# A change to a kernel

A Trainium2 kernel in raw Bass. Each change is traced through the code before it is run; then its result is given, and at the end why.

## The inputs

From the reference program:

~~~python
D_MODEL = 1024
BATCH = 1
SEQ = 2048
DEPTH = 1
EXPAND = 2
D_MIX = EXPAND * D_MODEL
D_CONV = D_MIX // 2
D_GMLP = D_MIX - D_CONV
CONV_GROUPS = 8
CONV_GROUP_DIM = D_CONV // CONV_GROUPS
GMLP_HEADS = 8
GMLP_HEAD_DIM = D_GMLP // GMLP_HEADS
CONV_WIDTH = 31
CONV_HALF = CONV_WIDTH // 2
CHUNK = 128
EPS = 1e-6
D_IN = 3 * D_CONV + 3 * D_GMLP
SPLITS = (D_CONV, 2 * D_CONV, 3 * D_CONV, 3 * D_CONV + D_GMLP, 3 * D_CONV + 2 * D_GMLP)
_first_inputs = first_inputs
_narrow_inputs = first_inputs
D_MIX_2 = D_MODEL
HYENA_WIDTH = D_MIX_2 // 2
POOL_WIDTH = D_MIX_2 - HYENA_WIDTH
HYENA_ORDER = 2
N_DIRECTIONS = 2
SHORT_CONV = 3
FILTER_EMB = 33
FILTER_BANDS = (FILTER_EMB - 1) // 2
FILTER_HIDDEN = 64
FAST_DECAY_PCT = 0.3
SLOW_DECAY_PCT = 1.5
DECAY_TARGET = 1e-2
POOL_WINDOWS = (2, 4, 8, 16)
POOL_GROUP = POOL_WIDTH // len(POOL_WINDOWS)
HYENA_IN = (HYENA_ORDER + 1) * HYENA_WIDTH
PROJ_WIDTH = HYENA_IN + HYENA_WIDTH + 2 * POOL_WIDTH
GRID_W = 64
ATT_HEADS = 8
def setup_inputs(seed=0):
    out = dict(first_inputs(seed))
    for name, value in second_inputs(seed + 1).items():
        if name != "x":
            out[name + "_2"] = value
    for name, value in third_inputs(seed + 2).items():
        if name != "x":
            out[name + "_3"] = value
    return out
def setup_inputs(seed=0):
    import zlib
    import numpy as np
    out = dict(_drawn_inputs(seed))
    spreads = {}
    factors = {'b_out_3': 8.0}
    for name, (base, spread) in spreads.items():
        noise = np.random.default_rng([zlib.crc32(name.encode()), seed]).standard_normal(out[name].shape)
        drawn = base * np.exp(spread * noise) if base else spread * noise
        out[name] = __import__('jax').numpy.asarray(drawn.astype(out[name].dtype))
    for name, factor in factors.items():
        out[name] = (out[name] * factor).astype(out[name].dtype)
    return out
~~~

## The kernel

This version passes the check below. Parts that the changes do not touch are left out, as marked.

~~~python
import math
from contextlib import ExitStack
import numpy as np
import concourse.bass as bass
from concourse import mybir
F32 = mybir.dt.float32
F32R = mybir.dt.float32r
ACT = mybir.ActivationFunctionType
ALU = mybir.AluOpType
AXX = mybir.AxisListType.X
S_LEN = 2048
D = 1024
# ... lines 13 to 19 left out
        self.c, self.sem, self.step, self.n, self.at = c, sem, step, n, {}
    def up(self, ev):
        self.n[0] += self.step
        if self.c.counting:
            assert ev not in self.at, ev
            self.at[ev] = self.n[0]
        assert self.at[ev] == self.n[0], ev
        return self.sem, self.step
# ... lines 28 to 32 left out
        return self.sem, max(self.at.values(), default=0)
class Count:
    def wait_ge(self, sem, value):
        return self
    def then_inc(self, sem, value):
        return self
# ... lines 39 to 45 left out
        self.c, self.banks = c, banks
        self.restart()
        self.bank, self.before = {}, {}
# ... lines 49 to 53 left out
        self.before[key] = self.held.get(b)
        self.held[b] = key
        self.bank[key] = b
# ... lines 57 to 59 left out
def make_context(nc, ctx, A):
    c = K()
    c.nc, c.A, c.counting = nc, A, True
# ... lines 63 to 78 left out
    c.banks = Banks(c, c.P)
# ... lines 80 to 85 left out
    def view(name, off, *dims, r=False):
        n = 1
        for d in dims:
            n *= d
        assert off + n <= c.NF, (name, off, dims)
        v = nc.alloc_sbuf_tensor_at(name, [128, n], F32R if r else F32, offset=base + 4 * off, align_bytes=4)[:, :]
        if len(dims) == 2:
            return v.rearrange("p (a b) -> p a b", b=dims[1])
        if len(dims) == 3:
            return v.rearrange("p (a b c) -> p a b c", b=dims[1], c=dims[2])
        return v
    c.view = view
    c.ident = view("ident", take(128), 128)
# ... lines 99 to 101 left out
    c.pcol = view("pcol", take(512), 4, 128)
    c.base = c.top
    c.R0 = 1330
    c.R1 = c.R0 + 16384
    c.R2 = c.R0 + 32768
    c.HH = [view(f"hh{tb}", c.R0 + 8192 * tb, 8, 512, r=True) for tb in range(4)]
    c.HL = [view(f"hl{tb}", c.R0 + 8192 * tb + 4096, 8, 512, r=True) for tb in range(4)]
# ... lines 109 to 113 left out
    c.by_act, c.by_dve = sig("bank_read_by_act"), sig("bank_read_by_dve")
# ... lines 115 to 123 left out
    return c.by_act[key] if key in c.by_act.at else c.by_dve[key]
def take_bank(e, c, key, banks=None):
    banks = banks or c.banks
    p = banks.take(key)
    before = banks.before[key]
    if before is not None:
        e.wait_ge(*emptied(c, before))
    return p
# ... lines 132 to 134 left out
class Stream:
# ... lines 136 to 139 left out
        self.todo, at = [], 0
# ... lines 141 to 144 left out
    def load(self, e, n):
        c = self.c
        if n >= len(self.tiles):
            return
        if n >= 2:
            e.wait_ge(*c.w_lo[self.blk, n - 2])
        dram, col = self.tiles[n]
        e.dma_start(self.raw[:, n % 2, :].rearrange("p (k n) -> p k n", k=8),
                    dram[:, col:col + 128].rearrange("(k p) n -> p k n", p=128)).then_inc(*c.w_raw[n % 2].up((self.blk, n)))
# ... lines 154 to 156 left out
    def high(self, e, n):
        c = self.c
        e.wait_ge(*c.w_raw[n % 2][self.blk, n])
        e.activation(self.H[:, n % self.ring, 0:1024], self.raw[:, n % 2, :], ACT.Copy).then_inc(*c.w_hi.up((self.blk, n)))
# ... lines 161 to 165 left out
    def cols(self, e, p, n, tb, pieces=range(8)):
# ... lines 167 to 173 left out
    def rows(self, e, out, n, i):
        c, s = self.c, n % self.ring
        tb, j = i // 4, (i % 4) * 128
# ... lines 177 to 184 left out
def out_half(e, c, p, KT, yh, yl, WO, h, before=None):
# ... lines 186 to 197 left out
def transform_constants():
# ... lines 199 to 217 left out
    wa = np.zeros((128, 2, 128))
    wb = np.zeros((128, 2, 128))
    for e in range(2):
        wa[e::2, e, :] = wk[:64]
        wb[:, e, e::2] = wai
    k["k_wa"] = wa.reshape(128, 256)
# ... lines 224 to 228 left out
    for b in range(32):
        for q in range(2):
            j = 2 * b + q
            re, im = slice(64 * q, 64 * q + 32), slice(64 * q + 32, 64 * q + 64)
            if j:
                th = TWO_PI * ((n2 * (j + 128 * k2)) % 4096) / 4096
                cs, sn = np.cos(th), np.sin(th)
                wx[re, b, 0, q], wx[im, b, 0, q] = cs, sn
                wx[re, b, 1, q], wx[im, b, 1, q] = -sn, cs
                wi[0, q, :, b, q, 0, :], wi[1, q, :, b, q, 0, :] = cs.T, -sn.T
                wi[0, q, :, b, q, 1, :], wi[1, q, :, b, q, 1, :] = sn.T, cs.T
# ... lines 240 to 256 left out
    L = S_LEN
# ... lines 258 to 264 left out
    tb = np.stack([2048 - n - 32 * i for n in range(32)])
# ... lines 266 to 273 left out
    for g, w in enumerate((2, 4, 8, 16)):
# ... lines 275 to 282 left out
def window_constants():
    win = np.zeros((2, 4, 16, 3, 32), np.float32)
    rwin = np.zeros((2, 4, 16, 12), np.float32)
    for pat, (q0, k0) in enumerate(((0, 0), (16, 8), (48, 32))):
# ... lines 287 to 297 left out
PROWS1 = [("c", 8), ("norm_g", 8), ("conv_b", 8), ("conv_ln_g", 8), ("conv_ln_b", 8), ("pre_norm_g_2", 8),
          ("conv_b_2", 12), ("pool_scale_2", 4), ("norm_h_g_2", 4), ("norm_p_g_2", 4), ("conv_w_2", 36)]
PROWS2 = [("b_in_3", 36), ("hg_norm_gain_3", 4), ("lb_fwd_logits_3", 8), ("lb_bwd_logits_3", 8),
          ("b_ada", 24), ("sg_ln_g", 8), ("sg_ln_b", 8)]
def flat_rows(a):
    while len(a.shape) > 1:
        letters = " ".join("abcd"[:len(a.shape)])
        a = a.rearrange(f"{letters} -> ({letters})")
    return a.rearrange("(r p) -> r p", p=128)
def param_cols(c):
    cols = {}
    for tile, table in enumerate((PROWS1, PROWS2)):
        at = 0
        for name, n in table:
            cols[name] = (tile, at, n)
            at += n
    def col(name):
        t, a, n = cols[name]
        return c.pcol[:, t, a:a + n]
    def convw(j, ch):
        r = j * 8 + ch
        return c.pcol[:, 2 + r // 124, r % 124:r % 124 + 1]
    c.cols, c.col, c.convw = cols, col, convw
def b1_layout(c):
    L = c.b1 = K()
    R0, R2, view, take = c.R0, c.R2, c.view, c.take
    param_cols(c)
# ... lines 325 to 331 stand in the diff
    tiles = [(w_in, col * 128) for ch in range(8) for col in (8 + ch, ch, 16 + ch, 40 + ch, 24 + ch)] + \
            [(w_in, 4096 + g * 128) for g in range(8)]
    L.W = Stream(c, 1, R2, 4, tiles, lambda n: 2 if n > 40 and n % 2 else 1)
    L.srow = view("ada_row", R2 + 8192, 2048)
    L.grow, L.brow = view("gate_row_sb", R2 + 10240, 1024), view("gate_bias", R2 + 11264, 1024)
    L.tmp = view("ht_tmp", R2 + 6144, 4, 512)
    L.junk = view("b1_junk", R2 + 6144, 1024)
    L.praw = view("par_raw", R2 + 8192, 4, 128)
    o = R2 + 10240
    L.AP = [view("conv_in0", o, 2080), view("conv_in1", o + 2080, 2080)]
    L.CV = view("conv_acc", o + 4160, 2048)
    L.sgt = view("b1_sig", o + 6208, 2, 512)
    L.ost = view("b1_ost", o + 7232, 2, 512)
    L.bst = view("v_stats", take(384), 16, 24)
    L.mv, L.rs = view("v_mv", take(32), 16, 2), view("v_rs", take(16), 16)
    L.s2 = view("x1_ss", take(32), 2, 16)
    L.WO = view("wo1", R0, 16, 2048, r=True)
    L.woraw = view("wo1_raw", R2 + 12288, 4, 1024)
    L.LD = view("o1_ld", R2, 4, 1024)
    L.BT, L.wsT = view("sg_bias", R2 + 4096, 8, 128), view("w_s_t", R2 + 5120, 8, 128)
    L.fg, L.gate = view("final_g", R2 + 6144, 1024), view("gate_b", R2 + 7168, 1024)
    p = [R2 + 8192, R2 + 12288]
    L.yh = [view(f"o1_yh{q}", p[q], 2, 1024, r=True) for q in range(2)]
    L.yl = [view(f"o1_yl{q}", p[q] + 2048, 2, 1024, r=True) for q in range(2)]
    L.sq = [view(f"o1_sq{q}", p[q] + 1024, 1024) for q in range(2)]
    L.red = [view(f"o1_red{q}", p[q] + 3072, 256) for q in range(2)]
    L.mu = [view(f"o1_mu{q}", p[q] + 3328, 128) for q in range(2)]
    L.rsd = [view(f"o1_rsd{q}", p[q] + 3456, 128) for q in range(2)]
    L.X, L.CB = view("o1_x", R2 + 16384, 1024), [L.LD[:, 0, :], view("o1_conv", R2 + 17408, 1024)]
    L.T = [view(f"o1_t{q}", p[q], 1024) for q in range(2)] * 8
    L.T[15] = L.CB[1]
    L.sq0 = view("o1_sq_first", p[0] + 2048, 1024)
    L.GR = c.nc.dram_tensor("gate_row", (1024,), F32, kind="Internal").ap()
    L.VR = c.nc.dram_tensor("v_rows", (S_LEN, D), F32, kind="Internal").ap()
    L.slots, n = [], 0
    for ch in range(8):
        L.slots += [("w", n), ("w", n + 1)]
        for tb in range(4):
# ... lines 370 to 374 left out
        for tb in range(4):
# ... lines 376 to 381 left out
    L.conv, jobs = {}, []
    for at, s in enumerate(L.slots):
        many = {"glu": 4, "a": 4, "gate": 4, "bg": 2, "u": 2, "v": 6, "conv": 62}.get(s[0], 0)
        L.conv[at], jobs = jobs[:many], jobs[many:]
        if s[0] == "conv":
            jobs = [(s[1], h, j) for h in range(2) for j in range(31)]
    L.conv_rest = jobs
    L.ostr, L.sgr, L.sg_user = {}, {}, {}
# ... lines 390 to 397 left out
    L.ost_at = {n: s for s, n in L.ostr.items()}
    sig, dsig = c.sig, c.dsig
    L.par_zero, L.par_ld, L.par_tr = sig("par_zero"), dsig("par_ld"), sig("par_turned")
    L.x_ld = [dsig(f"x_ld{q}") for q in range(4)]
    L.ost_out = [dsig(f"b1_out{q}", L.x_ld[q]) for q in range(2)]
    L.wa_ld = [dsig(f"w_ada_ld{q}") for q in range(2)]
    L.brow_ld = dsig("gate_bias_ld")
    L.stat, L.scaled = sig("b1_row_stats"), sig("b1_rows_scaled")
    L.ada, L.ms_done = sig("ada_done"), sig("ada_shift_scale")
    L.gate_st = dsig("gate_row_st")
    L.pads = sig("conv_pads")
    L.conv_step = sig("conv_step")
    L.cv_out = [dsig(f"conv_out{h}") for h in range(2)]
    L.ws_ld = [dsig(f"w_scale_ld{q}", s) for q, s in enumerate(L.wa_ld + [L.brow_ld, L.gate_st])]
    L.bn = sig("v_stats_done")
    L.wo_ld = [dsig(f"wo_ld{r}") for r in range(4)]
    L.wo_hi, L.wo_lo_dve, L.wo_lo_pool = sig("wo_hi"), sig("wo_lo_dve"), sig("wo_lo_pool")
    c.wo_ld, c.wo_hi, c.wo_lo_dve, c.wo_lo_pool = L.wo_ld, L.wo_hi, L.wo_lo_dve, L.wo_lo_pool
    L.mv_done, L.o_ld, L.c_ld = sig("v_mean_var"), [dsig(f"o1_ld{q}") for q in range(4)], dsig("o1_const_ld")
    L.o_act, L.o_dve, L.o_pool, L.o_pe = sig("o1_act"), sig("o1_dve"), sig("o1_pool"), sig("o1_pe")
    L.x_in = [dsig(f"x_in{q}", s) for q, s in enumerate(L.cv_out + L.o_ld[2:4])]
    L.cv_ld = [L.o_ld[0], dsig("o1_conv_ld", L.brow_ld)]
    L.xin, L.x1_st = dsig("o1_x_ld"), dsig("x1_st")
def b1_sp(e, c):
    L, A = c.b1, c.A
# ... lines 423 to 435 stand in the diff
            if j == 30:
                e.wait_ge(*L.conv_step[ch, h, 30])
                e.dma_start(c.Y[ch][:, h * 1024:(h + 1) * 1024], L.CV[:, h * 1024:(h + 1) * 1024]) \
                    .then_inc(*L.cv_out[h].up(ch))
    for at, s in enumerate(L.slots):
        if s[0] == "w":
            for n in L.W.todo[s[1]]:
                L.W.load(e, n + 2)
# ... lines 444 to 448 left out
        if s[0] == "v" and s[2] == 3 and s[3] % 4 == 2:
# ... lines 450 to 456 left out
            if i == 2:
                e.wait_ge(*c.proj[1, 44, ("v", 14)])
                e.wait_ge(*c.w_lo[1, 47])
                e.wait_ge(*L.ada["gate", 7])
# ... lines 461 to 470 left out
def b1_gate_part(e, c, q):
    L = c.b1
# ... lines 473 to 476 left out
    if q >= 2:
        e.wait_ge(*L.ada["gate", q - 2])
    e.dma_start(L.wg[q % 2], c.A["w_ada"][0][:, 2048 + 128 * q:2176 + 128 * q].rearrange("(k p) n -> p k n", p=128)).then_inc(*L.wa_ld[q % 2].up(q))
def b1_wo_load(e, c, k):
    L = c.b1
# ... lines 482 to 487 left out
    L = c.b1
    e.dma_start(L.CB[i % 2].rearrange("p (k t) -> p k t", k=8), by_channels(c.Y[0:8], i)).then_inc(*L.cv_ld[i % 2].up(("conv", i)))
def b1_gate_load(e, c, i):
    L = c.b1
    e.dma_start(L.LD[:, 1, :].rearrange("p (k t) -> p k t", k=8), by_channels(c.GD[0:8], i)).then_inc(*L.o_ld[1].up(i))
def b1_v_load(e, c, i):
    L = c.b1
    e.dma_start(L.LD[:, 2, :], L.VR[i * 128:(i + 1) * 128, :]).then_inc(*L.o_ld[2].up(i))
def b1_u_load(e, c, i):
    L = c.b1
    e.dma_start(L.LD[:, 3, :].rearrange("p (k t) -> p k t", k=8), by_channels(c.Y[8:16], i)).then_inc(*L.o_ld[3].up(i))
def b1_out_sp(e, c):
    L = c.b1
# ... lines 501 to 503 left out
    for i in range(16):
        if i < 15:
# ... lines 506 to 509 left out
            if i == 14:
                c.b2.W.load(e, 0)
# ... lines 512 to 515 left out
        if i == 15:
            e.wait_ge(*L.o_dve["l0", 15])
            c.b2.W.load(e, 1)
# ... lines 519 to 528 left out
    e.wait_ge(*L.o_pe["out", 15, 1])
    for j in range(4, 8):
        x1_load(e, c, j)
def b1_projected(c):
    L = c.b1
    return [c.proj[1, 46, ("v", 14)], c.w_lo[1, 47], c.by_act["v", 46, 3, 14], L.bn[3, 14, 1], L.cv_out[0][7], L.cv_out[1][7],
            L.ost_out[0].end(), L.ost_out[1].end(), L.wo_lo_dve[1, 10], L.wo_lo_pool[1, 11]]
# ... lines 536 to 550 stand in the diff
            if i:
                e.wait_ge(*L.stat["sq", i - 1])
            e.activation(L.junk, L.rows[i], ACT.Square, accum_out=L.ss[:, i:i + 1]).then_inc(*L.stat.up(("sq", i)))
    def factors(h):
        e.wait_ge(*L.stat["sq", 8 * h + 7])
# ... lines 556 to 585 stand in the diff
    for s in L.slots:
        if s[0] == "w":
            for n in L.W.todo[s[1]]:
                if n < 2:
                    continue
                if n == 2:
                    e.wait_ge(*c.ht_lo_dve[1, 30])
                    e.wait_ge(*c.ht_lo_pool[1, 31])
                if n == 3:
                    e.wait_ge(*L.ada["rows"])
                L.W.free(e, n, lambda m: (m, 3) if m < 40 else (m - m % 2, ("v", 14)))
                L.W.high(e, n)
# ... lines 598 to 606 left out
        elif s[0] in ("gate", "v"):
# ... lines 608 to 615 left out
            else:
# ... lines 617 to 619 left out
                e.activation(L.ost[:, r % 2, :], c.banks[s][:, :], ACT.Copy).then_inc(*c.by_act.up(s))
# ... lines 621 to 636 left out
    L = c.b1
    if r >= 2:
        e.wait_ge(*L.ost_out[r % 2][1, r - 2])
        before = L.ost_at[r - 2]
        if before[0] == "v":
            e.wait_ge(*L.bn[before[2], before[3], 1])
def b1_wo_high(e, c, k):
    L = c.b1
    e.wait_ge(*L.wo_ld[k % 4][1, k])
    e.activation(L.WO[:, k, 0:1024], L.woraw[:, k % 4, :], ACT.Copy).then_inc(*L.wo_hi.up((1, k)))
def b1_first_act(e, c, i):
    L, A = c.b1, c.A
# ... lines 649 to 653 left out
    elif i == 4:
        for g in range(2):
            e.wait_ge(*L.o_pe["wsT", g])
            e.activation(L.wsT[:, 4 * g:4 * g + 4, :].rearrange("p a b -> p (a b)"), c.banks["wsT", g][:, :], ACT.Copy) \
# ... lines 658 to 665 left out
    L, q = c.b1, i % 2
# ... lines 667 to 676 left out
    L, q = c.b1, i % 2
# ... lines 678 to 687 left out
def b1_out_act(e, c):
    L, A = c.b1, c.A
    for s in b1_projected(c):
        e.wait_ge(*s)
    def high(i):
        q = i % 2
        e.wait_ge(*L.o_pool["u", i])
        e.activation(L.yh[q][:, 1, :], L.LD[:, 3, :], ACT.Copy).then_inc(*L.o_act.up(("h1", i)))
        e.wait_ge(*L.o_dve["w", i])
        if i >= 2:
            e.wait_ge(*L.o_act["x1sq", i - 2])
        e.activation(L.yh[q][:, 0, :], L.CB[q], ACT.Copy).then_inc(*L.o_act.up(("h0", i)))
# ... lines 700 to 702 left out
        e.activation(T, L.X, ACT.Square, accum_out=s).then_inc(*L.o_act.up(("xsq", i)))
# ... lines 704 to 707 left out
        e.activation(T, L.X, ACT.Square, accum_out=L.s2[:, 1, i:i + 1]).then_inc(*L.o_act.up(("x1sq", i)))
    high(0)
# ... lines 710 to 716 left out
    for i in range(16):
        if i < 15:
            b1_squares(e, c, i + 1)
        else:
            e.wait_ge(*L.o_pool["l1", 15])
            c.b2.W.high(e, 0)
# ... lines 723 to 726 left out
        if i < 15:
            b1_norm_act(e, c, i + 1)
            high(i + 1)
    e.wait_ge(*c.by_dve["sp", 15, 1])
    c.b2.W.high(e, 1)
    for n in range(8):
        x1_high(e, c, n)
    result(15)
def b1_dve(e, c):
    L, col = c.b1, c.col
    e.memset(c.ones, 1.0).then_inc(*c.const_ms.up("ones"))
# ... lines 738 to 745 stand in the diff
            e.tensor_scalar(L.rows[i], L.rows[i], L.rstd[:, i:i + 1], None, ALU.mult).then_inc(*L.scaled.up(i))
    def turned(tb):
        for n in range(8 * tb + 1, 8 * tb + 8, 2):
            e.wait_ge(*c.rows_tr[1, n])
# ... lines 750 to 766 stand in the diff
        if n == 24:
            e.wait_ge(*c.rows_tr[1, 31])
        e.tensor_tensor(c.HL[tb][:, k, :], L.tmp[:, n % 4, :], c.HH[tb][:, k, :], ALU.subtract) \
            .then_inc(*c.ht_lo_dve.up((1, n)))
    for tb in range(4):
        for k in range(8):
            n = 8 * tb + k
# ... lines 774 to 796 left out
    for at, s in enumerate(L.slots):
# ... lines 798 to 813 left out
        elif s[0] == "v":
            kind, n, g, i = s
            r = L.ostr[s]
            if (g == 2 and i) or (g == 3 and i == 0):
# ... lines 818 to 820 left out
                e.wait_ge(*L.ada["gate", q])
# ... lines 822 to 834 left out
    L = c.b1
# ... lines 836 to 838 left out
    L = c.b1
# ... lines 840 to 858 left out
    L, q = c.b1, i % 2
# ... lines 860 to 877 left out
    L, q = c.b1, i % 2
# ... lines 879 to 904 left out
    L = c.b1
# ... lines 906 to 946 left out
def b1_pool(e, c):
    L = c.b1
    for n in range(2):
        L.W.low(e, n)
    for tb in range(4):
# ... lines 952 to 958 left out
    for q, (a, b) in enumerate(((0, 15), (2063, 2080))):
        for h in range(2):
            e.memset(L.AP[h][:, a:b], 0.0).then_inc(*L.pads.up(2 * q + h))
    for s in L.slots:
        if s[0] == "w":
            for n in L.W.todo[s[1]]:
                if n >= 2:
                    L.W.low(e, n)
# ... lines 967 to 980 left out
    for i in range(16):
# ... lines 982 to 984 left out
        else:
            for n in range(2):
                c.b2.W.low(e, n)
# ... lines 988 to 991 left out
    L = c.b1
    vb, ug = L.LD[:, 2, :], L.LD[:, 3, :]
    e.wait_ge(*c.by_dve["sp", i, 1])
    e.wait_ge(*L.o_ld[3][i])
    e.tensor_tensor(ug, ug, vb, ALU.mult).then_inc(*L.o_pool.up(("u", i)))
def b1_pe(e, c):
# ... lines 998 to 1014 stand in the diff
            p = take_bank(e, c, ("ht", 1, 8 * tb + k))
# ... lines 1016 to 1034 stand in the diff
            yield k
    for s in L.slots:
        if s[0] in ("glu", "a", "gate", "bg", "u"):
            kind, n, ch, tb = s
            p = take_bank(e, c, s)
            e.wait_ge(*c.w_lo[1, n])
            L.W.cols(e, p, n, tb, pieces(tb) if n == 0 else range(8)).then_inc(*c.proj.up((1, n, tb)))
        elif s[0] == "v":
            kind, n, g, i = s
            p = take_bank(e, c, s)
            e.wait_ge(*c.w_lo[1, n + 1])
            L.W.rows(e, p[:, 0:256], n, i)
            L.W.rows(e, p[:, 256:512], n, i + 1).then_inc(*c.proj.up((1, n, ("v", i))))
# ... lines 1048 to 1053 left out
    for i in range(15):
# ... lines 1055 to 1064 left out
        for h in range(2):
            p = take_bank(e, c, ("out", 1, i, h))
# ... lines 1067 to 1072 left out
def b1_last_out(e, c):
    L = c.b1
    yh, yl, WO = L.yh[1], L.yl[1], L.WO
    p = [take_bank(e, c, ("out", 1, 15, h)) for h in range(2)]
# ... lines 1077 to 1094 left out
def b1_gate_row(e, c, q):
    L = c.b1
    p = take_bank(e, c, ("gate", q))
    e.wait_ge(*L.wa_ld[q % 2][q])
    for k in range(8):
        t = e.matmul(p[0:1, 0:128], L.cs[:, k:k + 1], L.wg[q % 2][:, k, :], start=k == 0, stop=k == 7)
    t.then_inc(*L.ada.up(("gate", q)))
def b1_first_pe(e, c, i):
    L = c.b1
    if i == 4:
        e.wait_ge(*L.c_ld["ws"])
        wsr = L.X.rearrange("p (a b) -> p a b", b=128)
        for g in range(2):
            p = take_bank(e, c, ("wsT", g))
            for j in range(4):
                t = e.transpose(p[:, j * 128:(j + 1) * 128], wsr[:, 4 * g + j, :], c.ident)
            t.then_inc(*L.o_pe.up(("wsT", g)))
    elif i == 6:
        for g in range(2):
            p = take_bank(e, c, ("sum", g))
# ... lines 1115 to 1118 left out
def b1_means(e, c, i):
    L = c.b1
    p = take_bank(e, c, ("st", i))
# ... lines 1122 to 1124 left out
    for g in range(2):
        p = take_bank(e, c, ("sp", i, g))
# ... lines 1127 to 1130 left out
def x1_load(e, c, i):
# ... lines 1132 to 1134 left out
    e.dma_start(c.b2.rows[:, i % 8, :], c.X1[i * 128:(i + 1) * 128, :]).then_inc(*c.row_ld[i % 8].up((2, i)))
def x1_scaled(e, c, i):
    L = c.b2
    e.wait_ge(*c.row_ld[i % 8][2, i])
    e.wait_ge(*c.b1.o_act["rstd2a" if i < 12 else "rstd2", 1])
    e.tensor_scalar(L.rows[:, i % 8, :], L.rows[:, i % 8, :], c.rstd2[:, i:i + 1], None, ALU.mult).then_inc(*L.scaled.up(i))
def x1_turn(e, c, n):
    L, tb, k = c.b2, n // 8, n % 8
    p = take_bank(e, c, ("ht", 2, n))
    for j in range(4):
        if k == 0:
            e.wait_ge(*L.scaled[4 * tb + j])
        t = e.transpose(p[:, j * 128:(j + 1) * 128], L.rows[:, (4 * tb + j) % 8, k * 128:(k + 1) * 128], c.ident)
    t.then_inc(*c.rows_tr.up((2, n)))
def x1_high(e, c, n):
    tb, k, pre = n // 8, n % 8, c.col("pre_norm_g_2")
    e.wait_ge(*c.rows_tr[2, n])
    e.activation(c.HH[tb][:, k, :], c.banks["ht", 2, n][:, :], ACT.Copy, scale=pre[:, k:k + 1]).then_inc(*c.ht_hi.up((2, n)))
def x1_low(e, c, n):
    tb, k, pre = n // 8, n % 8, c.col("pre_norm_g_2")
# ... lines 1155 to 1157 left out
def b2_layout(c):
    L = c.b2 = K()
    R0, R2, view, sig, dsig = c.R0, c.R2, c.view, c.sig, c.dsig
# ... lines 1161 to 1163 left out
    L.W = Stream(c, 2, R2, 3, [(w_in, q * 128) for q in cols], lambda n: 1)
    o = R2 + 8192
    L.rows = view("b2_rows", o, 8, 1024)
    L.B = [view(f"b2_b{i}", o + 2064 * i, 2064) for i in range(4)]
    L.ost = view("b2_ost", o + 8256, 4, 512)
    L.ec = view("edge_counts", o + 10304, 4, 16)
    at_pw = c.take(512)
    L.pw = view("pool_w", at_pw, 4, 128)
    L.WF, L.Z, L.H = view("mlp_w", o + 8256, 3, 128), view("mlp_z", o + 8640, 512), view("mlp_h", o + 9152, 512)
    L.V, L.Q, L.fc = view("mlp_v", o + 9664, 512), view("mlp_q", at_pw, 512), view("mlp_fc", o + 10304, 8)
    L.GG = c.nc.dram_tensor("filter_hidden", (128, S_LEN), F32, kind="Internal").ap()
    L.slots = []
# ... lines 1176 to 1192 left out
    for q in range(12):
# ... lines 1194 to 1198 left out
        if q:
            L.slots.append(("turn", q - 1))
        L.slots.append(("taps", q))
    L.slots.append(("turn", 11))
    L.ostr = {}
# ... lines 1204 to 1207 left out
    L.pw_ld, L.ec_ld = dsig("pool_w_ld", B.wa_ld[0]), dsig("edge_ld", B.wa_ld[1])
    L.scaled = sig("b2_rows_scaled", B.scaled)
    L.pads, L.pool_step, L.taps = sig("b2_pads", B.pads), sig("pool_step"), sig("taps")
    L.mixed, L.turned = sig("pool_mixed", B.par_tr), sig("time_turned")
    L.st_out = dsig("time_out", B.cv_out[0])
    L.zero, L.m_ld, L.z_ld0, L.g_st = sig("mlp_zero"), dsig("mlp_ld"), dsig("mlp_z_ld", B.wa_ld[0]), dsig("hidden_st", B.par_ld)
    L.mlp_pe, L.mlp_dve, L.mlp_act = sig("mlp_pe"), sig("mlp_dve"), sig("mlp_act")
    L.TT, L.ST = L.B[2][:, 0:2048], L.B[3][:, 0:2048]
    o = R0 + 49929
    at_w = [R0, R0 + 2048, R0 + 4096, R0 + 30720, R0 + 32768, R0 + 34816, R0 + 10240, R0 + 12288]
    L.WO, L.woraw = [view(f"wo2_{k}", a, 2048, r=True) for k, a in enumerate(at_w)], [view(f"wo2_raw{k}", a, 2048) for k, a in enumerate(at_w)]
    L.ZT, L.YP = [view("y2_z0", R0 + 14336, 2, 2048), view("y2_z1", R0 + 22528, 2, 2048)], [view("y2_p0", R0 + 36864, 2, 2048), view("y2_p1", R0 + 6144, 2, 2048)]
    L.UT = [view("y2_u0", R0 + 18432, 2, 2048), view("y2_u1", R0 + 43008, 2, 2048)]
    L.yh, L.yl = [view(f"o2_yh{q}", R0 + 26624 + 2048 * q, 1024, r=True) for q in range(2)], [view(f"o2_yl{q}", R0 + 27648 + 2048 * q, 1024, r=True) for q in range(2)]
    L.yg, L.T, L.junk = view("o2_gated", R0 + 40960, 512), view("o2_t", R0 + 41472, 1024), view("o2_junk", R0 + 42496, 512)
    L.sq, L.pg = view("o2_sq", R0 + 47104, 1024), view("post_g", R0 + 48128, 1024)
    L.X = view("o2_x", R0 + 49152, 2, 1024)
    L.sm = view("o2_sum", c.base, 2, 128)
    L.st = view("o2_st", c.take(16), 2, 8)
    L.hb, L.tb, L.sb = Banks(c, [(c.P[0], c.P[1]), (c.P[2], c.P[3]), (c.P[4], c.P[5])]), Banks(c, [c.P[6]]), Banks(c, [c.P[7]])
    L.o_act, L.o_dve, L.o_pool, L.o_pe = sig("o2_act"), sig("o2_dve"), sig("o2_pool"), sig("o2_pe")
def o2_signals(c):
    L, B, H = c.b2, c.b1, c.hy
    dsig = c.dsig
    L.wo_ld = [dsig(f"wo2_ld{k}", s) for k, s in enumerate(c.wo_ld + B.o_ld)]
# ... lines 1233 to 1239 left out
def mlp_loads(c):
    L, A = c.b2, c.A
    out = []
    for h in range(2):
# ... lines 1244 to 1246 left out
        for q, nm in enumerate(("filt_freq_2", "filt_b1_2", "filt_b2_2", "filt_b3_2")):
            out.append((L.fc[64 * h:64 * h + 64, q:q + 1], A[nm].rearrange("l n -> n l")))
    return out
def b2_sp(e, c):
    L, A = c.b2, c.A
    for s in L.slots:
        if s[0] == "w":
            for n in L.W.todo[s[1]]:
                L.W.load(e, n + 2)
# ... lines 1256 to 1277 left out
        elif s[0] == "turn":
            n = s[1]
            e.wait_ge(*c.by_act["turn", n, 3])
# ... lines 1281 to 1297 left out
def b2_act(e, c):
    L, B = c.b2, c.b1
    for s in L.slots:
# ... lines 1301 to 1307 left out
        elif s[0] == "u":
# ... lines 1309 to 1315 left out
            e.activation(L.B[g % 2][:, 8 + tb * 512:8 + (tb + 1) * 512], c.banks[s][:, :], ACT.Copy).then_inc(*c.by_act.up(s))
# ... lines 1317 to 1331 left out
        elif s[0] == "p":
# ... lines 1333 to 1336 left out
            e.activation(L.B[q % 2][:, 1 + tb * 512:1 + (tb + 1) * 512], c.banks[s][:, :], ACT.Copy).then_inc(*c.by_act.up(s))
# ... lines 1338 to 1355 left out
        elif s[0] == "turn":
# ... lines 1357 to 1359 left out
            for jg in range(4):
                e.wait_ge(*L.turned[n, jg] if jg < 3 else L.turned[n])
                e.activation(L.ST[:, 512 * jg:512 * jg + 512], c.banks["turn", n, jg][:, :], ACT.Copy).then_inc(*c.by_act.up(("turn", n, jg)))
            if n == 11:
                hy_big_load(e, c, False)
def b2_dve(e, c):
# ... lines 1366 to 1378 left out
    for s in L.slots:
# ... lines 1380 to 1431 left out
        elif s[0] == "taps":
# ... lines 1433 to 1435 left out
            if n:
                e.wait_ge(*L.turned[n - 1])
# ... lines 1438 to 1467 left out
def b2_pe(e, c):
# ... lines 1469 to 1473 left out
    for s in L.slots:
        if s[0] in ("u", "zh", "p", "zp"):
# ... lines 1476 to 1481 left out
            L.W.cols(e, p, n, tb, range(8) if n else pieces(tb)).then_inc(*c.proj.up((2, n, tb)))
# ... lines 1483 to 1496 left out
        elif s[0] == "turn":
# ... lines 1498 to 1501 left out
            for jg in range(4):
# ... lines 1503 to 1506 left out
                t.then_inc(*L.turned.up((n, jg) if jg < 3 else n))
JOBS = [(0, 0), (0, 1), (1, 0), (1, 1), (0, 2), (0, 3), (1, 2), (1, 3)]
def hy_layout(c):
# ... lines 1510 to 1520 left out
    high = [view(f"hy_dec{4 + q}", al(512), 512) for q in range(4)]
# ... lines 1522 to 1529 left out
    L.SH = [c.nc.dram_tensor(f"sh{i}", (32, 128, 128), F32, kind="Internal").ap() for i in range(3)]
# ... lines 1531 to 1577 left out
def hy_decay(e, c, i, groups):
    L = c.hy
    cs = slice(JOBS[i][1] * 128, (JOBS[i][1] + 1) * 128)
# ... lines 1581 to 1600 left out
def hy_sp(e, c):
# ... lines 1602 to 1628 left out
    for i in range(8):
# ... lines 1630 to 1652 left out
        rows = L.SH[2].rearrange("b q n -> (b q) n").rearrange("(p m) n -> p m n", m=32)
        for g in range(4):
            e.dma_start(L.T2[:, 8 * g:8 * g + 8, :], rows[:, 8 * g:8 * g + 8, :]).then_inc(*L.b_ld[g].up(i))
# ... lines 1656 to 1666 left out
def hy_act(e, c):
# ... lines 1668 to 1680 left out
    def phase(name, i):
        od, ch = JOBS[i]
        cs = slice(ch * 128, (ch + 1) * 128)
        if name == "kgen":
            ak_free(i, "kgen")
            for g in range(8):
                e.wait_ge(*L.pe["wk", i, g])
                e.activation(flat(L.AK[:, 4 * g:4 * g + 4, :]), c.banks["wk", i, g][:, :], ACT.Copy).then_inc(*c.by_act.up(("wk", i, g)))
            rows = L.SH[0].rearrange("b q n -> (b q) n").rearrange("(p m) n -> p m n", m=32)
# ... lines 1690 to 1692 left out
            for g in range(4):
                e.wait_ge(*c.by_act["wk", i, 2 * g + 1])
                e.dma_start(rows[:, 8 * g:8 * g + 8, :], L.AK[:, 8 * g:8 * g + 8, :]).then_inc(*L.k_st.up((i, g)))
# ... lines 1696 to 1699 left out
        elif name == "da":
            if i:
                e.wait_ge(*L.a_st[i - 1, 3])
            rows = L.SH[1].rearrange("b q n -> (b q) n").rearrange("(p m) n -> p m n", m=32)
            for g in range(8):
                n2 = 4 * g
                e.wait_ge(*L.pe["da", i, g // 4, g % 4])
                e.activation(flat(L.AD[:, n2:n2 + 4, :]), c.banks["da", i, g // 4, g % 4][:, :], ACT.Copy).then_inc(*c.by_act.up(("da", i, g // 4, g % 4)))
                if g % 2:
# ... lines 1709 to 1712 left out
                    e.dma_start(rows[:, n2 - 4:n2 + 4, :], L.AD[:, n2 - 4:n2 + 4, :]).then_inc(*L.a_st.up((i, g // 2)))
            if i == 0:
                hy_decay(e, c, 1, range(8))
        elif name == "kspec":
            for g in range(1, 8, 2):
# ... lines 1718 to 1721 left out
                for h in range(2):
                    hs = slice(64 * h, 64 * h + 64)
                    e.activation(flat(L.KR[hs, ks, :]), p[0:64, :], ACT.Copy).then_inc(*L.kr.up((i, g, "re", h)))
                    done = c.by_act.up(("ks", i, g)) if h else L.kr.up((i, g, "im", h))
                    e.activation(flat(L.KI[hs, ks, :]), p[64:128, :], ACT.Copy, scale=-1.0 if h else 1.0).then_inc(*done)
        elif name == "binv":
            ak_free(i, "binv")
            for g in range(8):
                e.wait_ge(*L.pe["binv", i, g])
                e.activation(flat(L.AK[:, 4 * g:4 * g + 4, :]), c.banks["bi", i, g][:, :], ACT.Copy).then_inc(*c.by_act.up(("bi", i, g)))
# ... lines 1732 to 1807 left out
def hy_filter(e, c, i):
    L = c.hy
    od, ch = JOBS[i]
    cs = slice(ch * 128, (ch + 1) * 128)
# ... lines 1812 to 1819 left out
def hy_pe(e, c):
    L = c.hy
    def phase(name, i):
        od, ch = JOBS[i]
        cs = slice(ch * 128, (ch + 1) * 128)
# ... lines 1825 to 1914 left out
def o2_sp(e, c):
# ... lines 1916 to 1931 left out
    for i in range(16):
# ... lines 1933 to 1936 left out
        if i == 13:
            e.wait_ge(*L.o_pe["turn", 15])
# ... lines 1939 to 1941 left out
def o2_act(e, c):
    L = c.b2
    for k in range(8):
        e.wait_ge(*L.wo_ld[k][k])
        e.activation(L.WO[k][:, 0:1024], L.woraw[k][:, 1024:2048], ACT.Copy, scale=o2_gain(c, k)).then_inc(*c.wo_hi.up((2, k)))
    def pooled(i, part):
# ... lines 1948 to 1957 left out
        for r in range(2):
# ... lines 1959 to 1961 left out
            e.activation(to[:, hs].rearrange("p (k n) -> p k n", k=2), y, ACT.Copy if part == "hi" else ACT.Square).then_inc(*L.o_act.up((part, i, 1 + r)))
    def gated(i, part):
        if part == "hi":
            e.wait_ge(*c.by_dve["turn2", i])
            e.activation(L.yh[i % 2][:, 0:512], L.yg, ACT.Copy).then_inc(*L.o_act.up(("hi", i, 0)))
# ... lines 1967 to 2005 left out
def o2_dve(e, c):
    L = c.b2
    def gate(i):
# ... lines 2009 to 2012 left out
        for r in range(2):
# ... lines 2014 to 2016 left out
            if r == 0:
                e.wait_ge(*L.o_pe["turn", i])
# ... lines 2019 to 2094 left out
def o2_pe(e, c):
    L = c.b2
    def turn(i):
        p = take_bank(e, c, ("turn2", i), L.tb)
        for q in range(4):
            t = e.transpose(p[:, q * 128:(q + 1) * 128], L.UT[q // 2][:, q % 2, i * 128:(i + 1) * 128], c.ident)
        t.then_inc(*L.o_pe.up(("turn", i)))
# ... lines 2102 to 2137 left out
def b3_layout(c):
    L = c.b3 = K()
    view, sig, dsig, R0 = c.view, c.sig, c.dsig, c.R0
# ... lines 2141 to 2408 left out
def w3_load(e, c, n):
# ... lines 2410 to 2418 left out
    else:
        at = L.first_with[L.tiles[n][2]]
        e.wait_ge(*L.w_st[at % 4][at])
        e.dma_start(L.W[:, s, :].bitcast(F32), L.WD[at]).then_inc(*L.w_ld[n % 4].up(n))
def w3_store(e, c, n):
    L = c.b3
    e.wait_ge(*L.lo[n])
    e.dma_start(L.WD[n], L.W[:, w3_slot(n), :].bitcast(F32)).then_inc(*L.w_st[n % 4].up(n))
def w3_ready(L, n):
    return L.lo[n] if n < 36 else L.w_ld[n % 4][n]
def w3_high(e, c, n):
    L, s = c.b3, w3_slot(n)
    e.wait_ge(*L.w_ld[n % 4][n])
    e.activation(L.W[:, s, 0:1024], L.Wraw[:, s, 1024:2048], ACT.Copy).then_inc(*L.hi.up(n))
def w3_low(e, c, n):
    L, s = c.b3, w3_slot(n)
    e.wait_ge(*L.hi[n])
    e.tensor_tensor(L.W[:, s, 1024:2048], L.Wraw[:, s, 1024:2048], L.W[:, s, 0:1024], ALU.subtract).then_inc(*L.lo.up(n))
# ... lines 2437 to 2467 left out
def b3_sp(e, c):
# ... lines 2469 to 2513 left out
    def visit_values(v, g):
        pr, groups, g0, g1 = L.visits[v]
        s, cs = v % 2, slice(pr * 128, (pr + 1) * 128)
# ... lines 2517 to 2671 left out
def b3_act(e, c):
# ... lines 2673 to 2717 left out
    for s in L.order:
# ... lines 2719 to 2721 left out
        elif k == "turn_x":
            i = s[1]
            for g in range(2):
# ... lines 2725 to 2727 left out
                e.activation(L.HH[:, 4 * g:4 * g + 4, 128 * (i % 4):128 * (i % 4) + 128], v3(x2_bank(L, i, g)[:, :], 128), ACT.Copy).then_inc(*L.h_hi.up((i, g)))
# ... lines 2729 to 2741 left out
        elif k == "prod":
# ... lines 2743 to 2746 left out
            e.activation(L.AT[:, n % 2, :], L.ra["prod", n][:, 0:256], ACT.Copy).then_inc(*L.r_act.up((n, "at")))
        elif k == "state":
            n = s[1]
            if L.units[n][2]:
# ... lines 2751 to 2753 left out
                e.activation(L.KVS[:, n % 2, :], L.rb["kv", n][:, 256:512], ACT.Copy).then_inc(*c.by_act.up(("kv", n)))
        elif k == "out":
            n = s[1]
            tb, hd, d, h = L.units[n]
            if d and h:
# ... lines 2759 to 2762 left out
                e.activation(L.O[:, b % 2, :], L.ob["o", b][:, :], ACT.Copy).then_inc(*c.by_act.up(("o", b)))
# ... lines 2764 to 2768 left out
        elif k == "turn":
            m = s[1]
            w = 128 * len(step_bias(L, m)[1])
            e.wait_ge(*L.a_pe["turn", m])
            if m >= 3:
                e.wait_ge(*L.a_pe["val", m - 3])
            e.activation(L.PT[:, m % 3, 0:w], L.ab["turn", m][:, 0:w], ACT.Copy).then_inc(*c.by_act.up(("turn", m)))
        elif k == "wo_split":
            for q in range(s[1], s[1] + 4):
                e.wait_ge(*L.wo_ld[q % 4]["wo", q])
                e.activation(L.WO[:, q, 0:1024], L.WOraw[:, q, 1024:2048], ACT.Copy).then_inc(*L.wo_hi.up(q))
# ... lines 2780 to 2794 left out
        elif k == "y_split":
# ... lines 2796 to 2798 left out
            e.activation(L.Y2[b][:, 0:1024], L.Y2raw[b][:, 1024:2048], ACT.Copy).then_inc(*L.o_act.up(("hi", i)))
# ... lines 2800 to 2808 left out
def b3_dve(e, c):
# ... lines 2810 to 2938 left out
    for s in L.order:
# ... lines 2940 to 2978 left out
        elif k == "qk":
# ... lines 2980 to 2984 left out
            if m >= 4:
                e.wait_ge(*L.a_pe["turn", m - 4])
# ... lines 2987 to 3105 left out
def b3_pe(e, c):
# ... lines 3107 to 3195 left out
    def values(m):
# ... lines 3197 to 3200 left out
        e.wait_ge(*c.by_act["turn", m])
# ... lines 3202 to 3211 left out
    for s in L.order:
# ... lines 3213 to 3240 left out
        elif k == "turn":
# ... lines 3242 to 3246 left out
            t.then_inc(*L.a_pe.up(("turn", m)))
# ... lines 3248 to 3375 left out
~~~

## The check

Each version is built for the chip and then run in the instruction-level simulator with its race detector on. The run must end, and the outputs must be finite and agree with the reference within bounds. A version can fail by a data race, a semaphore race, a deadlock, NaN or inf, wrong values, a read of memory that it has not written, or a refusal by the build. The simulator fills memory that was never written with NaN and refuses most reads of bytes that still belong to an earlier tile.

## Change 1, to the kernel above

~~~diff
--- before.py
+++ after.py
@@ -325,7 +325,7 @@
     L.ss, L.rstd = view("b1_ss", take(16), 16), view("b1_rstd", take(16), 16)
     L.ms, L.cs = view("b1_ms", take(16), 16), view("b1_cs", take(8), 8)
     L.rows = [view(f"b1_x{i}", R0 + 16384 + i * 1024, 1024) for i in range(16)]
-    L.wa = view("w_ada", R0, 4, 8, 512)
+    L.wa = view("w_ada", R0, 8, 2048)
     L.xt = [view(f"x_t{tb}", o, 8, 512) for tb, o in enumerate((R2 + 10240, R2 + 14336, R0 + 16384, R0 + 24576))]
     L.wg = [view(f"w_gate{q}", R2 + 1024 * q, 8, 128) for q in range(2)]
     w_in = c.A["w_in"][0]
@@ -423,13 +423,21 @@
     e.dma_start(c.ident, A["k_ident"]).then_inc(*c.const_ld.up("ident"))
     e.dma_start(c.pair[:, :, :], A["k_pair"]).then_inc(*c.const_ld.up("pair"))
     w_ada = A["w_ada"][0]
-    for i in range(8):
+    for i in range(16):
         e.dma_start(L.rows[i], A["x"][0][i * 128:(i + 1) * 128, :]).then_inc(*L.x_in[i // 4].up(i))
-    for n in range(4):
-        e.dma_start(L.wa[:, n, :, :], w_ada[:, n * 512:(n + 1) * 512].rearrange("(k p) n -> p k n", p=128)).then_inc(*L.ws_ld[n].up(n))
-    for i in range(8, 16):
-        e.dma_start(L.rows[i], A["x"][0][i * 128:(i + 1) * 128, :]).then_inc(*L.x_in[i // 4].up(i))
-    L.W.load(e, 0)
+    e.wait_ge(*L.par_zero[0])
+    for tile, table in enumerate((PROWS1, PROWS2)):
+        at = 0
+        for name, n in table:
+            e.dma_start(L.praw[at:at + n, tile, :], flat_rows(A[name])).then_inc(*L.par_ld.up(name))
+            at += n
+    cw = A["conv_w"].rearrange("l w o (t p) -> (l w o t) p", p=128)
+    e.dma_start(L.praw[0:124, 2, :], cw[0:124, :]).then_inc(*L.par_ld.up("cw0"))
+    e.dma_start(L.praw[0:124, 3, :], cw[124:248, :]).then_inc(*L.par_ld.up("cw1"))
+    for q in range(4):
+        if q == 3:
+            L.W.load(e, 0)
+        e.dma_start(L.wa[:, 2 * q:2 * q + 2, :], w_ada[256 * q:256 * q + 256, 0:2048].rearrange("(k p) n -> p k n", p=128)).then_inc(*L.ws_ld[q].up(q))
     L.W.load(e, 1)
     def conv_out(steps):
         for ch, h, j in steps:
@@ -536,15 +544,6 @@
 def b1_act(e, c):
     L, A, col = c.b1, c.A, c.col
     e.wait_ge(*c.const_ms["eps"])
-    e.wait_ge(*L.par_zero[0])
-    for tile, table in enumerate((PROWS1, PROWS2)):
-        at = 0
-        for name, n in table:
-            e.dma_start(L.praw[at:at + n, tile, :], flat_rows(A[name])).then_inc(*L.par_ld.up(name))
-            at += n
-    cw = A["conv_w"].rearrange("l w o (t p) -> (l w o t) p", p=128)
-    e.dma_start(L.praw[0:124, 2, :], cw[0:124, :]).then_inc(*L.par_ld.up("cw0"))
-    e.dma_start(L.praw[0:124, 3, :], cw[124:248, :]).then_inc(*L.par_ld.up("cw1"))
     def squares(a, b):
         for i in range(a, b):
             e.wait_ge(*L.x_in[i // 4][i - i % 4 + 3])
@@ -556,30 +555,28 @@
         hs = slice(8 * h, 8 * h + 8)
         rsqrt(e, c, L.rstd[:, hs], L.ss[:, hs], 1.0 / D, L.stat, ("rstd", h))
     def ada_row(n):
-        e.wait_ge(*L.ada["mm", n])
-        e.activation(L.srow[0:1, n * 512:(n + 1) * 512], c.banks["ada", n][0:1, :], ACT.Copy).then_inc(*c.by_act.up(("ada", n)))
+        e.wait_ge(*L.ada["mm"])
+        e.activation(L.srow[0:1, n * 512:(n + 1) * 512], c.banks["ada"][32 * n:32 * n + 1, :], ACT.Copy).then_inc(*L.stat.up(("ada", n)))
     def turned(tb):
         for n in range(8 * tb, 8 * tb + 8, 2):
             e.wait_ge(*c.rows_tr[1, n])
             e.activation(L.xt[tb][:, n % 8, :], c.banks["ht", 1, n][:, :], ACT.Copy).then_inc(*c.by_act.up(("ht", 1, n)))
-    squares(0, 7)
+    squares(0, 8)
+    factors(0)
+    squares(8, 12)
+    turned(0)
     e.wait_ge(*c.by_dve["par"])
     e.activation(L.cs, col("c"), ACT.Silu).then_inc(*L.stat.up("cs"))
-    squares(7, 8)
-    factors(0)
-    ada_row(0)
-    turned(0)
-    ada_row(1)
+    squares(12, 14)
     turned(1)
-    squares(8, 13)
-    ada_row(2)
-    squares(13, 16)
+    squares(14, 16)
     factors(1)
-    ada_row(3)
-    for n in range(2):
-        L.W.high(e, n)
     turned(2)
     turned(3)
+    L.W.high(e, 0)
+    for n in range(2):
+        ada_row(n)
+    L.W.high(e, 1)
     for n in range(32):
         e.wait_ge(*L.ms_done["h", n])
         e.activation(c.HH[n // 8][:, n % 8, :], L.tmp[:, n % 4, :], ACT.Copy).then_inc(*c.ht_hi.up((1, n)))
@@ -738,8 +735,6 @@
     e.memset(c.eps, EPS).then_inc(*c.const_ms.up("eps"))
     e.memset(c.zb[:, :], 0.0).then_inc(*c.const_ms.up("zb"))
     e.memset(L.praw[:, :, :], 0.0).then_inc(*L.par_zero.up(0))
-    e.wait_ge(*L.par_tr[3])
-    e.tensor_copy(c.pcol[:, :, :].rearrange("p a b -> p (a b)"), c.banks["par"][:, :]).then_inc(*c.by_dve.up("par"))
     def scaled(h):
         e.wait_ge(*L.stat[("rstd", h), 1])
         for i in range(8 * h, 8 * h + 8):
@@ -750,17 +745,24 @@
             e.tensor_copy(L.xt[tb][:, n % 8, :], c.banks["ht", 1, n][:, :]).then_inc(*c.by_dve.up(("ht", 1, n)))
     scaled(0)
     turned(0)
+    e.wait_ge(*L.par_tr[3])
+    e.tensor_copy(c.pcol[:, :, :].rearrange("p a b -> p (a b)"), c.banks["par"][:, :]).then_inc(*c.by_dve.up("par"))
     turned(1)
     scaled(1)
+    turned(2)
+    turned(3)
     ba = col("b_ada")
+    e.wait_ge(*L.ada["mm"])
+    e.wait_ge(*L.stat["ada", 1])
+    for n in range(2, 4):
+        t = e.tensor_copy(L.srow[0:1, n * 512:(n + 1) * 512], c.banks["ada"][32 * n:32 * n + 1, :])
+    t.then_inc(*c.by_dve.up("ada"))
     e.wait_ge(*L.ada["rows"])
     e.wait_ge(*c.by_dve["par"])
     e.tensor_tensor(L.ms, c.banks["adac"][:, 0:16], ba[:, 0:16], ALU.add).then_inc(*c.by_dve.up("adac"))
     e.wait_ge(*c.by_dve["adac"])
     e.scalar_tensor_tensor(L.ms[:, 8:16], L.ms[:, 8:16], 1.0, col("norm_g"), ALU.add, ALU.mult).then_inc(*L.ms_done.up(0))
     e.wait_ge(*L.ms_done[0])
-    turned(2)
-    turned(3)
     def low(n):
         tb, k = n // 8, n % 8
         e.wait_ge(*c.ht_hi[1, n])
@@ -998,17 +1000,21 @@
     L = c.b1
     e.wait_ge(*c.const_ld["pair"])
     e.wait_ge(*c.const_ms["zb"])
-    p = take_bank(e, c, "par")
-    e.wait_ge(*L.par_ld["cw1"])
-    for t in range(4):
-        e.transpose(p[:, t * 128:(t + 1) * 128], L.praw[:, t, :], c.ident).then_inc(*L.par_tr.up(t))
-    e.wait_ge(*L.stat["cs"])
-    def ada(n):
-        p = take_bank(e, c, ("ada", n))
-        e.wait_ge(*L.ws_ld[n][n])
-        for k in range(8):
-            t = e.matmul(p[0:1, :], L.cs[:, k:k + 1], L.wa[:, n, k, :], start=k == 0, stop=k == 7)
-        t.then_inc(*L.ada.up(("mm", n)))
+    def params():
+        p = take_bank(e, c, "par")
+        e.wait_ge(*L.par_ld["cw1"])
+        for t in range(4):
+            e.transpose(p[:, t * 128:(t + 1) * 128], L.praw[:, t, :], c.ident).then_inc(*L.par_tr.up(t))
+    def ada(q):
+        p = take_bank(e, c, "ada") if q == 0 else c.banks["ada"]
+        if q == 0:
+            e.wait_ge(*L.stat["cs"])
+        e.wait_ge(*L.ws_ld[q][q])
+        for k in range(2 * q, 2 * q + 2):
+            for n in range(4):
+                t = e.matmul(p[32 * n:32 * n + 1, :], L.cs[:, k:k + 1], L.wa[:, k, n * 512:(n + 1) * 512], start=k == 0, stop=k == 7)
+        if q == 3:
+            t.then_inc(*L.ada.up("mm"))
     def turn(tb):
         e.wait_ge(*L.scaled[4 * tb + 3])
         for k in range(8):
@@ -1016,19 +1022,21 @@
             for j in range(4):
                 t = e.transpose(p[:, j * 128:(j + 1) * 128], L.rows[4 * tb + j][:, k * 128:(k + 1) * 128], c.ident)
             t.then_inc(*c.rows_tr.up((1, 8 * tb + k)))
+    turn(0)
+    params()
+    turn(1)
     ada(0)
-    turn(0)
     ada(1)
-    turn(1)
+    turn(2)
+    turn(3)
     ada(2)
     ada(3)
     pc = take_bank(e, c, "adac")
-    e.wait_ge(*c.by_act["ada", 3])
+    e.wait_ge(*L.stat["ada", 1])
+    e.wait_ge(*c.by_dve["ada"])
     for n in range(16):
         t = e.matmul(pc[:, n:n + 1], L.srow[0:1, n * 128:(n + 1) * 128], c.ones[0:1, 0:1], start=True, stop=True)
     t.then_inc(*L.ada.up("rows"))
-    turn(2)
-    turn(3)
     def pieces(tb):
         for k in range(8):
             e.wait_ge(*(c.ht_lo_pool if k % 2 else c.ht_lo_dve)[1, 8 * tb + k])
~~~

### Trace

1. The diff, hunk by hunk.
   - `L.wa` becomes [128, 8, 2048] at R0; it was 4×8×512.
   - SP loads all 16 rows, then waits `par_zero`, loads `praw` (`par_ld`), then loads four k-pair slices of `wa` (`ws_ld[q]`), with `W.load(0)` before q=3.
   - ACT loses the `praw` loads. Its order becomes squares, factors, `turned(0..3)`, `W.high(0)`, two `ada_row` copies counted on `stat`, then `W.high(1)`.
   - DVE copies "par" after `turned(0)`, runs `turned(2)` and `turned(3)` before the shift and scale work, and copies two ada rows, counted as `by_dve["ada"]`.
   - PE uses one bank "ada" with outputs at partitions 0, 32, 64, 96. Its order is turn 0, params, turn 1, ada 0, ada 1, turn 2, turn 3, ada 2, ada 3, adac.

2. `wa` space. 8·2048 = 16384 words, and the old shape was 4·8·512 = 16384. It covers R0 to R0+16384, and `rows[0]` begins at R0+16384. No growth and no overlap.

3. `wa` contents. For q=1 the DMA writes k 2 and 3 from DRAM rows 256 to 511; `(k p) n` makes row 256 k=2. PE reads `L.wa[:, 2:4]` after `ws_ld[1][1]`. For q=3, rows 768 to 1023 give k 6 and 7. Each `ws_ld` has one DMA, so its wait means full arrival. Closed.

4. Does `praw` get zeroed before its loads, and loaded before it is read? DVE's memset raises `par_zero`, and SP waits for it. PE waits `par_ld["cw1"]`, the last and total count of all these loads, so completion out of order does no harm. `srow` shares R2+8192 with `praw`, but ACT writes it only after `ada["mm"]`, later in PE order than the four transposes. Closed.

5. Are the four interleaved accumulation groups in one bank legal? k=0 issues n=0..3 with start, at partitions 0, 32, 64, 96. The Trainium skill's PSUM page says a starting matmul clears bits over the bank and only the 32-partition quadrants it writes, so groups in different quadrants are independent. The output starts are legal column tiles, and K stays the full 128 rows, so no different row tiles are involved. Closed.

6. Do ACT and DVE read bank "ada" together? ACT copies partitions 0 and 32 and raises `stat["ada", 0]` and `stat["ada", 1]`. DVE runs `e.wait_ge(*L.stat["ada", 1])` before its copies of 64 and 96. PE waits for both before it reads `srow`. Only ACT raises `stat` here, so the moved counts do not mix engines. Closed.

7. Does `xt[2]` (R0+16384) overwrite live rows? It covers rows 0 to 3, read by turn 0; writers wait `rows_tr[1, 16]` or later. `xt[3]` at R0+24576 covers rows 8 to 11, read by turn 2, and its writers wait `rows_tr[1, 24]` or later. Both close.

8. The bank rotation. `take_bank` asks `p = banks.take(key)` and then waits `emptied(c, before)`, where `before` is the key last held in that bank (`self.before[key] = self.held.get(b)`, `self.held[b] = key`). The line choosing `b` is left out. The printed lines keep only the last holder per bank and contain no call that releases or pins one. `c.P[0]` to `c.P[7]` are eight banks. Taking them in rotation gives this table.
   - turn 0: ht0..ht7 in banks 0..7.
   - params: "par" in bank 0, after ht0 is emptied by ACT.
   - turn 1: ht8..ht14 in banks 1..7; ht15 in bank 0 after "par".
   - ada(0): "ada" in bank 1, after ht8. ada(1) reuses it through `c.banks["ada"]`, with no take.
   - turn 2: ht16..ht21 in banks 2..7, ht22 in bank 0, ht23 in bank 1.

9. Do the early takes stop? "par" waits for ACT's `turned(0)`, which follows `squares(8, 12)` and needs turn 0, earlier on PE. ht15 waits for `by_dve["par"]`, which DVE reaches after `turned(0)`. "ada" waits for ACT's copy of ht8 in `turned(1)`, and `cs` precedes that on ACT. turn 2 waits `scaled[11]`; DVE gets there after `turned(1)`, and ACT's `factors(1)` follows its own `turned(1)`. All of these move.

10. Can ht23 be taken? Its bank last held "ada". ACT now counts its ada copies on `L.stat`, so "ada" is not in `by_act.at`, and `emptied` gives `c.by_dve["ada"]`. DVE raises that only after `e.wait_ge(*L.ada["mm"])`. PE raises `mm` only in `ada(3)`, after turn 2 and turn 3. PE therefore waits at ht23 for an event whose cause is later in its own stream.

11. Could DVE get past it anyway? DVE is in `turned(2)`, which handles odd n: 17, 19, 21, 23. At n=23 it waits `rows_tr[1, 23]`, which PE raises after taking the bank. ACT passes ht22, then in `turned(3)` waits `rows_tr[1, 24]`. Nothing else raises `by_dve` to the "ada" value, since DVE's count is held below it by its own order.

12. Does another start of the rotation help? "ada" stays open across ht16..ht31, sixteen takes over eight banks, so any rotation returns to its bank at the eighth take, whatever the first bank was. In the old order each ada group was finished within its own call, so its bank could always be emptied. A bank choice that skips open banks would avoid this, but no printed line marks a bank open.

13. Weighing. Addresses, DMA counts, quadrant accumulation and the shared bank reads close. The circular wait, PE at ht23 on DVE's "ada" copy and DVE on PE's ht23, is met on every schedule, early in the first block and before any output. The remaining doubt is the unseen line that picks a bank. The forecast is a deadlock.

Verdict before the run: it deadlocks (chance of passing: 12 in 100).

### Result

The version deadlocked.

~~~text
DeadlockException: Deadlock detected!
simulate(): machine quiescent with 42 timeline(s) still parked — deadlock:
  core 0 I-24675: parked on SemWait { wait: SyncWait { sync_type: semaphore, id: 107, ant_name: Some("w_lo"), wait_mode: sem_ge_imm, wait_value: Some(1), wait_reg: None }, receive_overhead_ns: 0 }
  core 0 I-27773: parked on SemWait { wait: SyncWait { sync_type: semaphore, id: 112, ant_name: Some("rows_turned"), wait_mode: sem_ge_imm, wait_value: Some(25), wait_reg: None }, receive_overhead_ns: 8 }
  core 0 I-34003: parked on SemWait { wait: SyncWait { sync_type: semaphore, id: 112, ant_name: Some("rows_turned"), wait_mode: sem_ge_imm, wait_value: Some(24), wait_reg: None }, receive_overhead_ns: 7 }
[cut]
~~~

## Trying a fix

Steps 10 and 11 found this. The printed `rows_turned` waits for 25 and 24 match `rows_tr[1, 24]` (ACT) and `rows_tr[1, 23]` (DVE); `w_lo` is downstream, and the cut hides PE's wait. The repair must leave no take between "ada" being taken and `mm`.

~~~diff
--- before.py
+++ after.py
@@ -1026,8 +1026,8 @@
     params()
     turn(1)
+    turn(2)
+    turn(3)
     ada(0)
     ada(1)
-    turn(2)
-    turn(3)
     ada(2)
     ada(3)
~~~

With a rotation, "ada" follows ht24 in its bank, which ACT empties in `turned(3)`. `mm` then needs only `cs` and the four `ws_ld` loads, and "adac" takes the next bank. The row copies follow `mm` on ACT and DVE. No count or SBUF address moves. What remains is a hidden fault, such as the first DVE row copy having no increment of its own, or the left-out bank choice. Both weigh little. Chance of passing: 85 in 100.

The patched version passed the check.

The run confirms that taking "ada" after turns 2 and 3 removes the deadlock; the patched version was not run on a chip. It cures the fault and keeps the k-pair loads and the shared bank, but no longer runs the first two slices' matmuls before turns 2 and 3. "Must leave no take" is too strong: under the rotation, up to seven do not return to its bank. The rotation rests on a left-out line. Keeping the "ada" bank out of the rotation is another place to mend.

## Why change 1 failed

The rule that decides the case comes from the code: `take_bank` makes PE wait until the bank's last key is emptied, and a key can be emptied only after its last matmul. No take on PE that returns to an open bank may stand before that matmul. Before the change, every ada group took its own bank and closed in the same call. A chip would hang too (not run): the Trainium skill's page "Debugging Trainium Hangs" names unsatisfiable semaphore waits as a cause of hangs.

The trace in hindsight. The forecast was right, and by the real cause. Steps 8, 10 and 11 decided it, and they hold. Steps 8 and 12 rested on the left-out line that chooses the bank; the deadlock and the pass of the patched version agree with a plain rotation that does not skip open banks, but do not print it. The four-quadrant accumulation of step 5 passed in the simulator with the patched version; on a chip it is not run.

To carry over. When a change splits one PSUM accumulation around other work that takes banks in rotation, count the takes between its first and last matmul: if they reach the number of banks, the wait to empty the open bank may depend on its own later matmuls.
